# Two Winograd products of the gate projections moved ahead into the retention and attention phases, parked in DRAM and added back in the z phase

A Trainium2 kernel in Tile, reviewed for correctness before it was run.

## The reference

~~~python
import jax, jax.numpy as jnp
from jax import lax
import numpy as np
D_MODEL = 1024
BATCH = 1
SEQ = 1024
DEPTH = 1
N_META = 16
CHUNK = 128
META_PAD = CHUNK - N_META
RET_HEADS = 4
RET_DK = 128
RET_DV = 256
ATT_HEADS = 8
ATT_GROUPS = 2
ATT_HD = 128
WINDOW = 128
ROPE_THETA = 10000.0
EPS = 1e-6
NEG_INF = -1e30
RET_QK = RET_HEADS * RET_DK
RET_V = RET_HEADS * RET_DV
ATT_Q = ATT_HEADS * ATT_HD
ATT_KV = ATT_GROUPS * ATT_HD
IN_SPLIT = (RET_QK, RET_QK, RET_V, RET_V, ATT_Q, ATT_KV, ATT_KV, ATT_Q, D_MODEL, D_MODEL)
D_IN = 2 * RET_QK + 2 * RET_V + 2 * ATT_Q + 2 * ATT_KV + 2 * D_MODEL
kernel_name = "hybrid_retention_swa_encoder_block"
def _rms_norm(x, w):
    xf = x.astype(jnp.float32)
    y = xf * lax.rsqrt(jnp.mean(xf * xf, axis=-1, keepdims=True) + EPS)
    return (y * w.astype(jnp.float32)).astype(x.dtype)
def _split_in(z):
    parts = []
    start = 0
    for size in IN_SPLIT:
        parts.append(z[..., start:start + size])
        start += size
    return parts
def _rotary(t, pos):
    d = t.shape[-1]
    half = d // 2
    inv = ROPE_THETA ** (-jnp.arange(half, dtype=jnp.float32) * 2.0 / d)
    ang = pos[:, None] * inv[None, :]
    cos = jnp.cos(ang)[None, :, None, :]
    sin = jnp.sin(ang)[None, :, None, :]
    tf = t.astype(jnp.float32)
    t1, t2 = tf[..., :half], tf[..., half:]
    return jnp.concatenate([t1 * cos - t2 * sin, t2 * cos + t1 * sin], axis=-1)
def _pad_front(t):
    return jnp.pad(t, ((0, 0), (META_PAD, 0)) + ((0, 0),) * (t.ndim - 2))
def _retention_direction(q, k, v, log_gamma, strict):
    B, L, H, DK = q.shape
    DV = v.shape[-1]
    nc = L // CHUNK
    q = q.reshape(B, nc, CHUNK, H, DK)
    k = k.reshape(B, nc, CHUNK, H, DK)
    v = v.reshape(B, nc, CHUNK, H, DV)
    idx = jnp.arange(CHUNK, dtype=jnp.float32)
    rel = idx[:, None] - idx[None, :]
    vis = (rel > 0) if strict else (rel >= 0)
    decay = jnp.where(vis[None], jnp.exp(jnp.where(vis, rel, 0.0)[None] * log_gamma[:, None, None]), 0.0)
    s = jnp.einsum("bnihd,bnjhd->bnhij", q, k) * decay[None, None]
    inner = jnp.einsum("bnhij,bnjhv->bnihv", s, v)
    k_decay = jnp.exp((CHUNK - 1 - idx)[:, None] * log_gamma[None, :])
    kv = jnp.einsum("bnjhd,bnjhv->bnhdv", k * k_decay[None, None, :, :, None], v)
    chunk_decay = jnp.exp(CHUNK * log_gamma)[None, :, None, None]
    def step(state, kv_c):
        return chunk_decay * state + kv_c, state
    _, s_prev = lax.scan(step, jnp.zeros((B, H, DK, DV), jnp.float32), jnp.moveaxis(kv, 1, 0))
    s_prev = jnp.moveaxis(s_prev, 0, 1)
    q_decay = jnp.exp((idx + 1.0)[:, None] * log_gamma[None, :])
    cross = jnp.einsum("bnihd,bnhdv->bnihv", q * q_decay[None, None, :, :, None], s_prev)
    return (inner + cross).reshape(B, L, H, DV)
def _bidirectional_retention(q, k, v, log_gamma_f, log_gamma_b):
    fwd = _retention_direction(q, k, v, log_gamma_f, False)
    flip = lambda t: jnp.flip(t, axis=1)
    bwd = flip(_retention_direction(flip(q), flip(k), flip(v), log_gamma_b, True))
    return fwd + bwd
def _windowed_sink_attention(q, k, v, sink):
    B, Lp, H, hd = q.shape
    G = k.shape[2]
    R = H // G
    nb = Lp // CHUNK
    qb = q.reshape(B, nb, CHUNK, G, R, hd)
    def band(t):
        tp = jnp.pad(t, ((0, 0), (CHUNK, CHUNK), (0, 0), (0, 0))).reshape(B, nb + 2, CHUNK, G, hd)
        return jnp.concatenate([tp[:, :-2], tp[:, 1:-1], tp[:, 2:]], axis=2)
    kb, vb = band(k), band(v)
    km, vm = k[:, META_PAD:CHUNK], v[:, META_PAD:CHUNK]
    qpos = jnp.arange(Lp).reshape(nb, CHUNK)
    kpos = (jnp.arange(nb)[:, None] - 1) * CHUNK + jnp.arange(3 * CHUNK)[None, :]
    kp = kpos[:, None, :]
    ok = (jnp.abs(qpos[:, :, None] - kp) <= WINDOW) & (kp >= CHUNK) & (kp < Lp)
    scale = ATT_HD ** -0.5
    s_band = jnp.einsum("bnqgrd,bnkgd->bngrqk", qb, kb) * scale
    s_band = jnp.where(ok[None, :, None, None], s_band, NEG_INF)
    s_meta = jnp.einsum("bnqgrd,bmgd->bngrqm", qb, km) * scale
    s = jnp.concatenate([s_band, s_meta], axis=-1)
    sink_l = sink.astype(jnp.float32).reshape(G, R)[None, None, :, :, None, None]
    m = jnp.maximum(jnp.max(s, axis=-1, keepdims=True), sink_l)
    p = jnp.exp(s - m)
    p = p / (jnp.sum(p, axis=-1, keepdims=True) + jnp.exp(sink_l - m))
    o = (jnp.einsum("bngrqk,bnkgd->bnqgrd", p[..., :3 * CHUNK], vb)
         + jnp.einsum("bngrqm,bmgd->bnqgrd", p[..., 3 * CHUNK:], vm))
    return o.reshape(B, Lp, H, hd)
def _hybrid_layer(h, pre_w, w_in, dec_f, dec_b, ret_nw, w_rb, sink, w_ab, w_o, post_w):
    B, T, _ = h.shape
    u = _rms_norm(h, pre_w)
    z = u @ w_in
    rq, rk, rv, rg, aq, ak, av, ag, gr, ga = _split_in(z)
    pos = jnp.arange(T, dtype=jnp.float32)
    rq = _pad_front(_rotary(rq.reshape(B, T, RET_HEADS, RET_DK), pos))
    rk = _pad_front(_rotary(rk.reshape(B, T, RET_HEADS, RET_DK), pos) * (RET_DK ** -0.5))
    rv = _pad_front(rv.reshape(B, T, RET_HEADS, RET_DV).astype(jnp.float32))
    lg_f = jax.nn.log_sigmoid(dec_f.astype(jnp.float32))
    lg_b = jax.nn.log_sigmoid(dec_b.astype(jnp.float32))
    o_r = _bidirectional_retention(rq, rk, rv, lg_f, lg_b)[:, META_PAD:]
    mu = jnp.mean(o_r, axis=-1, keepdims=True)
    var = jnp.mean(jnp.square(o_r - mu), axis=-1, keepdims=True)
    o_r = ((o_r - mu) * lax.rsqrt(var + EPS)).reshape(B, T, RET_V)
    o_r = o_r * ret_nw.astype(jnp.float32) * jax.nn.silu(rg.astype(jnp.float32))
    y_r = o_r.astype(h.dtype) @ w_rb
    aq = _pad_front(_rotary(aq.reshape(B, T, ATT_HEADS, ATT_HD), pos))
    ak = _pad_front(_rotary(ak.reshape(B, T, ATT_GROUPS, ATT_HD), pos))
    av = _pad_front(av.reshape(B, T, ATT_GROUPS, ATT_HD).astype(jnp.float32))
    o_a = _windowed_sink_attention(aq, ak, av, sink)[:, META_PAD:].reshape(B, T, ATT_Q)
    o_a = o_a * jax.nn.silu(ag.astype(jnp.float32))
    y_a = o_a.astype(h.dtype) @ w_ab
    mix = jax.nn.sigmoid(gr) * y_r + jax.nn.sigmoid(ga) * y_a
    out = mix @ w_o
    return h + _rms_norm(out, post_w)
def setup_inputs(seed: int = 0) -> dict:
    key = jax.random.key(seed)
    ks = jax.random.split(key, 12)
    f32 = jnp.float32
    nrm = jax.random.normal
    base_decay = jnp.log(2.0 ** (5.0 + jnp.arange(RET_HEADS, dtype=f32)) - 1.0)
    return {
        "x": nrm(ks[0], (BATCH, SEQ, D_MODEL), f32),
        "meta_tokens": nrm(ks[1], (N_META, D_MODEL), f32),
        "pre_norm_w": 1.0 + 0.02 * nrm(ks[2], (DEPTH, D_MODEL), f32),
        "w_in": nrm(ks[3], (DEPTH, D_MODEL, D_IN), f32) * D_MODEL ** -0.5,
        "ret_decay_fwd": base_decay[None] + 0.1 * nrm(ks[4], (DEPTH, RET_HEADS), f32),
        "ret_decay_bwd": base_decay[None] + 0.1 * nrm(ks[5], (DEPTH, RET_HEADS), f32),
        "ret_norm_w": 1.0 + 0.02 * nrm(ks[6], (DEPTH, RET_V), f32),
        "w_ret_branch": nrm(ks[7], (DEPTH, RET_V, D_MODEL), f32) * RET_V ** -0.5,
        "attn_sink": 0.5 * nrm(ks[8], (DEPTH, ATT_HEADS), f32),
        "w_attn_branch": nrm(ks[9], (DEPTH, ATT_Q, D_MODEL), f32) * ATT_Q ** -0.5,
        "w_out": nrm(ks[10], (DEPTH, D_MODEL, D_MODEL), f32) * D_MODEL ** -0.5,
        "post_norm_w": 1.0 + 0.02 * nrm(ks[11], (DEPTH, D_MODEL), f32),
    }
def reference(x, meta_tokens, pre_norm_w, w_in, ret_decay_fwd, ret_decay_bwd, ret_norm_w,
              w_ret_branch, attn_sink, w_attn_branch, w_out, post_norm_w):
    B = x.shape[0]
    meta = jnp.broadcast_to(meta_tokens.astype(x.dtype)[None], (B, N_META, x.shape[-1]))
    h = jnp.concatenate([meta, x], axis=1)
    for layer in range(DEPTH):
        h = _hybrid_layer(h, pre_norm_w[layer], w_in[layer], ret_decay_fwd[layer], ret_decay_bwd[layer],
                          ret_norm_w[layer], w_ret_branch[layer], attn_sink[layer], w_attn_branch[layer],
                          w_out[layer], post_norm_w[layer])
    return h[:, N_META:]
_drawn_inputs = setup_inputs
def setup_inputs(seed=0):
    import zlib
    import numpy as np
    out = dict(_drawn_inputs(seed))
    spreads = {}
    factors = {}
    for name, (base, spread) in spreads.items():
        noise = np.random.default_rng([zlib.crc32(name.encode()), seed]).standard_normal(out[name].shape)
        drawn = base * np.exp(spread * noise) if base else spread * noise
        out[name] = __import__('jax').numpy.asarray(drawn.astype(out[name].dtype))
    for name, factor in factors.items():
        out[name] = (out[name] * factor).astype(out[name].dtype)
    return out
~~~

## The kernel before

This version passed the check below.

Parts that the change does not touch are left out, as marked.

~~~python
from contextlib import ExitStack
import concourse.bass as bass
import concourse.tile as tile
from concourse import mybir
from concourse._compat import with_exitstack
F32 = mybir.dt.float32
R = mybir.dt.float32r
AF = mybir.ActivationFunctionType
ALU = mybir.AluOpType
D = 1024
SEQ = 1024
NM = 16
T = NM + SEQ
P = 128
KT = D // P
NB = SEQ // P
NH = 4
EPS = 1e-6
SCALE = 128 ** -0.5
PIECES = [(0, 272), (272, 528), (528, 784), (784, 1040)]
HALVES = [(16, 528), (528, 1040)]
MW = 416
FILL = {**{h: (8, 8, 0, 8, 8, 8, 8, 0) for h in range(3)}, 3: (16, 16, 0, 16, 14, 10, 8, 0)}
N_GATE = 3
U_QK, U_V, U_G = 0, 4, 8
U_AK, U_AV, U_AQ, U_AG = 12, 13, 14, 18
U_GR, U_GA = 22, 26
def cols(c):
    return (0, NM) if c == 0 else (NM + P * (c - 1), NM + P * c)
@with_exitstack
def block_kernel(ctx: ExitStack, tc: tile.TileContext, xT, x, w_in, w_rb, w_ab, w_out, vecs, dec, sink,
                 post_w, rope, tab, out):
    nc = tc.nc
    PSUM = bass.MemoryType.PSUM
    keep = ctx.enter_context(tc.tile_pool(name="keep", bufs=1))
    w_stack = ExitStack()
    wp = w_stack.enter_context(tc.tile_pool(name="wp", bufs=1, side="right"))
    ps = ctx.enter_context(tc.tile_pool(name="ps", bufs=1, reuse_waits="tile", space=PSUM))
    dram = ctx.enter_context(tc.tile_pool(name="dram", bufs=1, space=bass.MemoryType.DRAM))
    banks = {"pj": 3, "p1": 2, "p2": 2, "p3": 1}
    def bank(tag, name):
        return ps.tile([P, 512], F32, tag=tag, bufs=banks[tag], name=name)
    pj, p1, p2, p3 = ((lambda name, tag=tag: bank(tag, name)) for tag in banks)
    oTr_d = dram.tile([KT, P, SEQ], F32, tag="oTr", name="oTr_d")
    oTa_d = dram.tile([KT, P, SEQ], F32, tag="oTa", name="oTa_d")
    mx_d = dram.tile([KT, P, SEQ], F32, tag="mx", name="mx_d")
    tg_d = dram.tile([2 * KT, P, SEQ], F32, tag="tg", name="tg_d")
    xs_d = {n: dram.tile([4, P, 512], F32, tag=f"xs{n}", name=f"xs{n}") for n in ("T1", "T2", "T3", "T4")}
    pre_d = {n: [dram.tile([P, 4, 512], F32, tag=f"pre{n}{s}", name=f"pre{n}{s}") for s in range(2)]
             for n in ("T1", "T2", "T3", "T4")}
    def mm3(o, ah, al, bh, bl, first, last, free_group=False):
        kw = {"skip_group_check": True} if free_group else {}
        nc.tensor.matmul(o, ah, bh, start=first, stop=False, **kw)
        nc.tensor.matmul(o, al, bh, start=False, stop=False, **kw)
        return nc.tensor.matmul(o, ah, bl, start=False, stop=last, **kw).ins
    def pool_hi(o, i):
        return nc.gpsimd.tensor_scalar(o, i, 1.0, 1.0, op0=ALU.mult, op1=ALU.mult).ins
    def dve_lo(o, i, hi):
        return nc.vector.tensor_tensor(o, i, hi.bitcast(F32), ALU.subtract).ins
    vec = keep.tile([P, 2 * KT], F32, name="vec")
    sinkc = keep.tile([P, 8], F32, name="sinkc")
    nsink = keep.tile([P, 8], F32, name="nsink")
    dtab = keep.tile([P, 28], F32, name="dtab")
    rcol = keep.tile([P, 9], F32, name="rcol")
    rbc = keep.tile([P, T], F32, name="rbc")
    rnw = keep.tile([P, KT], F32, name="rnw")
    mhalf = keep.tile([P, 16], F32, name="mhalf")
    nc.vector.memset(mhalf, -0.5)
    def load_w(src, u, act=False):
        hi, lo = [], []
        for s in range(2):
            raw = keep.tile([P, 4, 256], F32, tag="wr", bufs=2, name=f"wr{u}_{s}")
            nc.sync.dma_start(raw, src[u, :, 4 * s:4 * s + 4, :])
            h = wp.tile([P, 4, 256], R, tag="wh", bufs=4, name=f"wh{u}_{s}")
            l = wp.tile([P, 4, 256], R, tag="wl", bufs=4, name=f"wl{u}_{s}")
# ... lines 76 to 83 left out
    big = [[keep.tile([P, 4, T], R, name=f"big{i}_{s}") for i in range(2)] for s in range(2)]
    xh = [big[0][k // 4][:, k % 4] for k in range(KT)]
    xl = [big[1][k // 4][:, k % 4] for k in range(KT)]
    def proj(w, m0, a, b, name):
        wh, wl = w
        t = pj(name)
# ... lines 90 to 95 left out
    xm = wp.tile([P, KT, 2 * 32], R, name="xm")
    nc.vector.memset(xm.bitcast(F32), 0.0)
    def pack_meta():
        for i in range(2):
            for s in range(2):
                nc.vector.tensor_copy(xm[:, 4 * i:4 * i + 4, 32 * s:32 * s + NM], big[s][i][:, :, 0:NM].bitcast(F32))
    def projT(w, c, name, meta=None, between=None):
        wh, wl = w
        a, b = cols(c)
# ... lines 105 to 122 left out
    ra = ra_stack.enter_context(tc.tile_pool(name="ra", bufs=1, reuse_waits="tile"))
    ident = ra.tile([P, P], F32, name="ident")
    cr = ra.tile([P, T], F32, name="cr")
    sr = ra.tile([P, T], F32, name="sr")
    def rope_evac(t, a, b, o, nm):
        n = b - a
        m1 = ra.tile([P, 512], F32, tag="m1", bufs=2, name=f"m1_{nm}")
        m2 = ra.tile([P, 512], F32, tag="m2", bufs=2, name=f"m2_{nm}")
# ... lines 131 to 135 left out
    DT = ra.tile([P, NH, P], F32, name="DT")
    tabt = ra.tile([P, 3 * P + 5], F32, name="tabt")
    idx = tabt[:, 3 * P:3 * P + 5]
    mask = ra.tile([P, MW], F32, name="mask")
    warm = ra.tile([P, 1], F32, name="warm")
    ones, onef = (ra.tile([P, 2], t, name=n) for n, t in (("ones", R), ("onef", F32)))
    dect, neg, na, e, e2, s_, ss, acc, lg = (ra.tile([P, 8], F32, name=n) for n in (
        "dect", "neg", "na", "e", "e2", "s_", "ss", "acc", "lg"))
    ecst, ex = (ra.tile([P, 28], F32, name=n) for n in ("ecst", "ex"))
    ms, r2 = (ra.tile([P, 9], F32, name=n) for n in ("ms", "r2"))
    qd = ra.tile([P, 2 * NH, NB], F32, name="qd")
    kdr = ra.tile([P, 2 * NH, 9], F32, name="kdr")
# ... lines 148 to 176 left out
    def decay_table(hs):
        for h in hs:
            t = ra.tile([P, P], F32, tag="dd", bufs=2, name=f"dd{h}")
# ... lines 180 to 183 left out
    def evac_qk0(*pieces):
        if 0 not in qk:
            qk[0] = [], ra.tile([P, 4, 272], F32, tag="kp", bufs=2, name="kr0")
        q, kt = qk[0]
        for i in pieces:
# ... lines 189 to 191 left out
            else:
                o = ra.tile([P, 512], F32, tag="q", bufs=6, name=f"qr0_{i}")
# ... lines 194 to 196 left out
    with tc.tile_pool(name="setup", bufs=1, reuse_waits="tile") as st:
        xr = [st.tile([P, T], F32, tag="xr", bufs=KT, name=f"xr{k}") for k in range(KT)]
        wt = [], []
        raws = []
        for i in range(2):
            raws.append(keep.tile([P, 4, 256], F32, tag="wr", bufs=2, name=f"wr0_{i}"))
            for j, lst in enumerate(wt):
                lst.append(wp.tile([P, 4, 256], R, tag="wl" if j else "wh", bufs=4, name=f"w0_{i}_{j}"))
# ... lines 205 to 248 left out
        for k in range(KT):
# ... lines 250 to 272 left out
            squares.append(st.tile([P, T], F32, tag="sq", bufs=4, name=f"sq{k}"))
# ... lines 274 to 284 left out
        sqh, sql = (st.tile([P, T], R, name=n) for n in ("sqh", "sql"))
# ... lines 286 to 296 left out
        vmeta0 = ra.tile([P, 272], F32, tag="ak", bufs=2, name="vmeta0")[0:NM, 0:256]
# ... lines 298 to 315 left out
    def row_factors(cs):
        t = p1(f"rb{cs[0]}")
        base = cols(cs[0])[0]
        for c in cs:
            a, b = cols(c)
            n = b - a
            rw = ra.tile([P, P], F32, tag="rw", bufs=3, name=f"rw{c}")
# ... lines 323 to 339 left out
    va = va_stack.enter_context(tc.tile_pool(name="va", bufs=1, reuse_waits="tile"))
    vraw = va.tile([P, NB, 256], F32, name="vraw")
    vm = va.tile([P, 256], R, name="vm")
    vmt = va.tile([NM, 256], F32, name="vmt")
    r_stack = ExitStack()
    rp = r_stack.enter_context(tc.tile_pool(name="rp", bufs=1, reuse_waits="tile"))
    def gen_qk(h):
        w = load_w(w_in, U_QK + h)
        q, kt = [], ra.tile([P, 4, 272], F32, tag="kp", bufs=2, name=f"kr{h}")
        qk[h] = (q, kt)
        for i, (a, b) in enumerate(PIECES):
            t = yield from proj(w, P, a, b, f"pk{h}_{i}")
            rope_evac(t, a, b, kt[:, i], f"k{h}_{i}")
            yield
        for i, (a, b) in enumerate(HALVES):
            t = yield from proj(w, 0, a, b, f"pq{h}_{i}")
            o = ra.tile([P, 512], F32, tag="q", bufs=6, name=f"qr{h}_{i}")
            rope_evac(t, a, b, o, f"q{h}_{i}")
            q.append(o)
            yield
    pend = []
    def retention(h, fill):
        q, kt = qk[h]
        qh, ql = [], []
        for i in range(2):
            a = rp.tile([P, 512], R, tag="qh", bufs=2, name=f"qh{h}_{i}")
            b = rp.tile([P, 512], R, tag="ql", bufs=2, name=f"ql{h}_{i}")
            qh.append(a)
            ql.append(b)
        wv = wv0 if h == 0 else load_w(w_in, U_V + h)
        kvb = [None] + [rp.tile([P, 256], F32, tag="kvb", bufs=NB - 1, name=f"kvb{h}_{c}") for c in range(1, NB)]
        op = [rp.tile([P, 256], F32, tag="op", bufs=NB, name=f"op{h}_{c}") for c in range(NB)]
        vmeta = rp.tile([NM, 256], F32, tag="vmeta", bufs=2, name=f"vmeta{h}")
# ... lines 373 to 377 left out
        def ksl(c):
            if c == 0:
                return kt[:, 0, 0:NM]
            i = (c - 1) // 2
            o = P * ((c - 1) % 2) + (NM if i == 0 else 0)
            return kt[:, i, o:o + P]
        def stage1(c):
            n = NM if c == 0 else P
            pv = first.pop(0) if first else projT(wv, c, f"pv{h}_{c}", vmeta)
            vh = rp.tile([P, 256], R, tag="vh", bufs=4, name=f"vh{h}_{c}")
            vl = rp.tile([P, 256], R, tag="vl", bufs=4, name=f"vl{h}_{c}")
# ... lines 389 to 395 left out
            for d in ("f", "b"):
# ... lines 397 to 399 left out
                a = rp.tile([P, P], R, tag="kh" + d, bufs=2, name=f"kh{d}{h}_{c}")
                b = rp.tile([P, P], R, tag="kl" + d, bufs=2, name=f"kl{d}{h}_{c}")
# ... lines 402 to 406 left out
            if c > 0:
                sd = rp.tile([P, P], F32, tag="sd", bufs=3, name=f"sd{h}_{c}")
                a = rp.tile([P, P], R, tag="sh", bufs=3, name=f"sh{h}_{c}")
                b = rp.tile([P, P], R, tag="sl", bufs=3, name=f"sl{h}_{c}")
# ... lines 411 to 413 left out
                s = (a, b)
            st1[c] = (n, vh, vl, kd, s)
        def split_state(sr_, nm):
            a = rp.tile([P, 256], R, tag="Sh", bufs=2, name=f"Sh{nm}")
            b = rp.tile([P, 256], R, tag="Sl", bufs=2, name=f"Sl{nm}")
            state["S"] = pool_hi(a, sr_)
            dve_lo(b, sr_, a)
            return a, b
        def stage2(c):
            n, vh, vl, kd, s = st1.pop(c)
            if c > 0:
                fh, fl = state["fs"]
                pa = p3(f"pa{h}_{c}")
                mm3(pa[:, 0:256], s[0], s[1], vh, vl, True, True)
                mm3(pa[:, 256:512], qs(qh, c), qs(ql, c), fh, fl, True, True)
                o = op[c - 1]
                nc.scalar.activation(o, pa[:, 0:256], AF.Copy, scale=rcol[:, c:c + 1])
                nc.vector.scalar_tensor_tensor(o, pa[:, 256:512], qdf(h, c), o, op0=ALU.mult, op1=ALU.add)
            if kd:
                pk = p2(f"pkv{h}_{c}")
            if "f" in kd:
                a, b = kd["f"]
                mm3(pk[:, 0:256], a[0:n], b[0:n], vh[0:n], vl[0:n], True, True)
                new = rp.tile([P, 256], F32, tag="S", bufs=2, name=f"Sf{h}_{c}")
                if c == 0:
                    nc.vector.tensor_copy(new, pk[:, 0:256])
                else:
                    nc.vector.scalar_tensor_tensor(new, state["f"], cdf(h), pk[:, 0:256], op0=ALU.mult, op1=ALU.add)
                state["f"] = new
                state["fs"] = split_state(new, f"f{h}_{c}")
            if "b" in kd:
                a, b = kd["b"]
                mm3(pk[:, 256:512], a, b, vh, vl, True, True)
                nc.scalar.copy(kvb[c - 1], pk[:, 256:512])
        stage1(0)
        for i in range(2):
            pool_hi(qh[i], q[i])
            dve_lo(ql[i], q[i], qh[i])
        for c in range(9):
            if c < 8:
                stage1(c + 1)
            if c == 1:
                while pend:
                    pend.pop(0)()
            if h == 0 and c == 4:
                pins.extend((state["v"], state["vl"], state["S"]))
# ... lines 460 to 470 left out
        def finish(c):
# ... lines 472 to 475 left out
            if c % 2 == 0:
                ost[0] = rp.tile([P, 2, 256], F32, tag="ost", bufs=2, name=f"ost{h}_{c}")
# ... lines 478 to 484 left out
        for c in range(NB, 0, -1):
            o = op[c - 1]
            if c > 1:
                nxt = kvb[c - 1]
                if c < NB:
                    nxt = rp.tile([P, 256], F32, tag="S", bufs=2, name=f"Sb{h}_{c}")
# ... lines 491 to 498 left out
            bs = rp.tile([P, 6], F32, tag="bs", bufs=2, name=f"bs{h}_{c}")
            mv = rp.tile([P, 2], F32, tag="mv", bufs=2, name=f"mv{h}_{c}")
            rs = rp.tile([P, 1], F32, tag="rs", bufs=2, name=f"rs{h}_{c}")
# ... lines 502 to 518 left out
        pend.extend([lambda: finish(2), lambda: finish(1)])
    def filler(gens):
        def it():
            for g in gens:
                yield from g
        i = it()
        def fill(n=1):
            for _ in range(n):
                next(i, None)
        def drain():
            for _ in i:
                pass
# ... lines 531 to 533 left out
    def gen_aq(hp, i):
# ... lines 535 to 538 left out
        for e_ in range(2):
            t = yield from proj(wq[hp], P * e_, a, b, f"paq{hp}_{i}{e_}")
            o = ra.tile([P, 512], F32, tag="q", bufs=6, name=f"aq{hp}_{i}{e_}")
# ... lines 542 to 546 left out
    def gen_ak(g):
        if not wak:
            wak.append(load_w(w_in, U_AK))
        kh, kl = (ra.tile([P, 4, 272], R, tag="kp", bufs=2, name=f"kT{s}{g}") for s in "hl")
        kT[g] = (kh, kl)
        for i, (a, b) in enumerate(PIECES):
            t = yield from proj(wak[0], P * g, a, b, f"pak{g}_{i}")
            o = ra.tile([P, 272], F32, tag="ak", bufs=2, name=f"akr{g}_{i}")
# ... lines 555 to 563 left out
    SUMS = ("T1", (0, 0), (0, 1), (0, 0)), ("T3", (0, 1), (1, 1), (0, 1)), ("T2", (1, 1), (1, 1), (0, 0)), (
        "T4", (1, 0), (1, 0), (1, 1))
    def sums_of_x(pool):
        x = {}
        def load(k):
            for i, j in ((0, 0), (0, 1), (1, 1), (1, 0)):
                x[k, i, j] = t = pool.tile([P, 512], F32, tag="xs", bufs=11, name=f"xs{i}{j}{k}")
# ... lines 571 to 577 left out
        def store(k):
            for n, o, a, b in SUMS:
                nc.sync.dma_start(xs_d[n][k], x[k, *o])
        load(0)
        for k in range(6):
            if k < 3:
                load(k + 1)
            if k < 4:
                make(k)
            if 0 < k < 5:
                store(k - 1)
            yield
    def pre_split(k, tile_, src):
        x = {}
        for i, j in ((0, 0), (0, 1), (1, 1), (1, 0)):
            x[i, j] = t = gtile(f"w{i}{j}{k}")
            src(t, 4 * i + k, j)
        for n, o, a, b in SUMS:
            nc.vector.tensor_tensor(x[o], x[a], x[b], ALU.subtract)
            h, l = (tile_(f"w{n}{k}{e_}", s, R) for s, e_ in enumerate("hl"))
            nc.scalar.copy(h, x[o])
            nc.sync.dma_start(pre_d[n][0][:, k], h.bitcast(F32))
            dve_lo(l, x[o], h)
            nc.sync.dma_start(pre_d[n][1][:, k], l.bitcast(F32))
    def gen_gate(u):
        w = load_w(w_in, U_GR + u)
        for a, b in HALVES:
            for e_ in range(2):
                t = yield from proj(w, P * e_, a, b, f"pgt{u}_{a}{e_}")
                o = ra.tile([P, 512], F32, tag="m1", bufs=2, name=f"gt{u}_{a}{e_}")
                nc.vector.tensor_tensor(o, t, rbc[:, a:b], ALU.mult)
                nc.scalar.activation(o, o, AF.Tanh, scale=0.5)
                nc.sync.dma_start(tg_d[2 * u + e_, :, a - NM:b - NM], o)
                yield
    with tc.issue_after(normed):
        evac_qk0(2)
        decay_table((0,))
        evac_qk0(3, 5)
    for h in range(NH):
        fill, drain = filler([*([gen_qk(h + 1)] if h < 3 else [gen_ak(0), gen_aq(0, 0), gen_gate(7)])])
        if h == 0:
            with tc.issue_after(normed):
                nc.vector.tensor_tensor(qd, rcol[:, 1:9].unsqueeze(1).to_broadcast([P, 2 * NH, NB]),
                                        dtab[:, 8:16].unsqueeze(2).to_broadcast([P, 2 * NH, NB]), ALU.mult)
        with tc.issue_after(rotated):
            retention(h, fill)
            drain()
    while pend:
        pend.pop(0)()
    r_stack.close()
    half = [slice(NM, NM + 512), slice(NM + 512, T)]
    B = {"B11": [big[s][0][:, :, half[0]] for s in range(2)], "T1": [big[s][0][:, :, half[1]] for s in range(2)],
         "B21": [big[s][1][:, :, half[0]] for s in range(2)], "B22": [big[s][1][:, :, half[1]] for s in range(2)]}
    PROD = {1: ("A11", "B11"), 2: ("A12", "B21"), 3: ("S4", "B22"), 4: ("A22", "T4"), 5: ("S1", "T1"),
            6: ("S2", "T2"), 7: ("S3", "T3")}
    free = ["pj"] * 3
    POST = {2: (0, 0), 7: (1, 1), 3: (0, 1), 4: (1, 0)}
    last = "o", 3, 4
    sub, mul, add = ALU.subtract, ALU.mult, ALU.add
    def stage(name, j=0, dt=F32):
        return (yp if j else lp).tile([P, 512], dt, tag=f"sg{int(j)}", bufs=8 if j else 7, name=name)
    def gtile(name):
        return gp.tile([P, 512], F32, tag="g", bufs=6, name=name)
    def split_b(n, k, src):
        h, l = B[n]
        nc.scalar.copy(h[:, k], src)
        dve_lo(l[:, k], src, h[:, k])
    class Phase:
        def __init__(self, nm, seq, load, post, fetch=None, apart=(), early=()):
            self.nm, self.seq, self.load, self.post, self.fetch = nm, seq, load, post, fetch
            self.apart, self.early = apart, early
            self.raw, self.s, self.ops, self.u = {}, {}, {}, {}
            self.cur = None
        def block(self, u, n):
            i, j = int(n[1]) - 1, int(n[2]) - 1
            if (u, j) not in self.raw:
                self.load(self.raw_tile(u, j), u, j)
            return self.raw[u, j][:, :, P * i:P * i + P]
        def raw_tile(self, u, j):
            t = (lp if u % 2 else keep).tile([P, 4, 256], F32, tag="wr", bufs=2, name=f"wr{self.nm}{u}_{j}")
            self.raw[u, j] = t
            return t
        def split(self, u, p, src):
            h, l = (lp.tile([P, 4, P], R, tag=t, bufs=LEAD, name=f"{t}{self.nm}{u}_{p}") for t in ("lh", "ll"))
            nc.scalar.copy(h, src)
            dve_lo(l, src, h)
            self.ops[u, p] = h, l
        def prepare(self, u, p):
            if self.cur is not None and u // 2 != self.cur:
                self.raw = {}
            self.cur = u // 2
            g = nc.vector.tensor_tensor
            if self.fetch and p in POST and u not in self.early:
                self.fetch(u, *POST[p])
            if p in (1, 2, 4):
                self.split(u, p, self.block(u, PROD[p][0]))
            elif p == 7:
                t = lp.tile([P, 4, P], F32, tag="st", bufs=3, name=f"st{self.nm}{u}S3")
                g(t, self.block(u, "A11"), self.block(u, "A21"), sub)
                self.split(u, 7, t)
            elif p == 5:
                t = self.s[u] = lp.tile([P, 4, P], F32, tag="st", bufs=3, name=f"st{self.nm}{u}S")
                g(t, self.block(u, "A21"), self.block(u, "A22"), add)
                self.split(u, 5, t)
                g(t, t, self.block(u, "A11"), sub)
            elif p == 6:
                t = self.s[u]
                self.split(u, 6, t)
                if u in self.early:
                    del self.s[u]
                else:
                    g(t, self.block(u, "A12"), t, sub)
            elif u in self.early:
                t = lp.tile([P, 4, P], F32, tag="st", bufs=3, name=f"st{self.nm}{u}S4")
                g(t, self.block(u, "A21"), self.block(u, "A22"), add)
                g(t, t, self.block(u, "A11"), sub)
                g(t, self.block(u, "A12"), t, sub)
                self.split(u, 3, t)
            else:
                self.split(u, 3, self.s.pop(u))
        def product(self, u, p):
            if (self.nm, u, p) == last:
                return self.last_product(u, p)
            st = self.u.setdefault(u, {})
            at = {1: "X", 6: "X", 7: "W" if u in self.apart else "X", 5: "Y", 3: "V" if u in self.early else "Y", 2: "Z",
                  4: "W" if u in self.apart else "X"}[p]
            new = at not in st
            if new:
                b = free.pop(0)
                st[at] = bank(b, f"b{self.nm}{u}_{p}"), b
            t = st[at][0]
            h, l = self.ops.pop((u, p))
# ... lines 710 to 713 left out
        def last_product(self, u, p):
# ... lines 715 to 717 left out
            for a in (0, 256):
                t = bank(free.pop(0), f"b{self.nm}{u}_{p}_{a}")
                s = slice(a, a + 256)
                for k in range(4):
                    mm3(t[:, 0:256], h[:, k], l[:, k], bh[:, k, s], bl[:, k, s], k == 0, k == 3)
                with tc.high_priority(200):
                    nc.vector.tensor_tensor(o[:, s], o[:, s], t[:, 0:256], ALU.add)
                    o_tail(o, a)
        def combine(self, u, p, st):
            def new(tag):
                return (lp if tag == "c1" else yp).tile([P, 512], F32, tag=tag, bufs=2, name=f"{tag}{self.nm}{u}")
            def copy(tag):
                st[tag] = new(tag)
                nc.scalar.copy(st[tag], st["X"][0])
            def plus(o, i, at):
                nc.vector.tensor_tensor(o, i, st[at][0], add)
                return o
            def done(at):
                free.append(st[at][1])
            apart, early = u in self.apart, u in self.early
            if p == 1:
                copy("c1")
            elif p == 2:
                self.post(u, 0, 0, plus(st["c1"], st["c1"], "Z"))
                done("Z")
            elif p == 6:
                copy("u2")
                if apart:
                    done("X")
                    st["u3"] = plus(new("u3"), st["u2"], "W")
                if early:
                    plus(st["u2"], st["u2"], "V")
                    done("V")
                    self.post(u, 0, 1, plus(st["u2"], st["u2"], "Y"))
            elif p == 7 and not apart:
                copy("u3")
                if (self.nm, u) == last[:2]:
                    done("X")
            elif p == 3 and not early:
                self.post(u, 0, 1, plus(new("c5") if apart else st["u2"], st["u2"], "Y"))
                done("Y")
            elif p == 4 and apart:
                self.post(u, 1, 0, plus(st["u2"], st["u2"], "W"))
                done("W")
            elif p == 4:
                self.post(u, 1, 0, st["X"][0], new("c5"))
                done("X")
            if "u3" in st and "Y" in st and "c22" not in st:
                st["c22"] = plus(new("c5") if (self.nm, u) == last[:2] else st["u3"], st["u3"], "Y")
                self.post(u, 1, 1, st["c22"])
                if early:
                    done("Y")
    LEAD = 6
    ORDER = (1, 5, 6, 2, 7, 3, 4)
    def sequence(n, first=ORDER):
        if n % 2:
            l, o = sequence(n - 1, first), [(n - 1, p) for p in ORDER]
            return l[:14] + o[:5] + l[14:15] + o[5:] + l[15:]
        return [(u + e_, p) for u in range(0, n, 2) for p in (ORDER if u else first) for e_ in range(2)]
# ... lines 777 to 779 left out
    def get_sum(n):
        for k in range(4):
            t = stage(f"x{n}{k}", n in ("T2", "T3"))
            nc.sync.dma_start(t, xs_d[n][k])
            split_b(n, k, t)
    def refill(nm, src):
        x = {}
        def load(i, j):
            def f():
                for k in range(4):
# ... lines 790 to 792 left out
        def minus(o, a, b):
            nc.vector.tensor_tensor(x[*o], x[*a], x[*b], sub)
        def plain(n, i, j):
            def f():
                for k in range(4):
                    split_b(n, k, x[i, j, k])
            return f
        def t1():
            for k in range(4):
                minus((0, 0, k), (0, 1, k), (0, 0, k))
                split_b("T1", k, x[0, 0, k])
        def t2():
            for k in range(4):
                minus((0, 0, k), (1, 1, k), (0, 0, k))
                split_b("T2", k, x[0, 0, k])
        def t3():
            for k in range(4):
                minus((0, 1, k), (1, 1, k), (0, 1, k))
        def b21():
            for k in range(4):
                split_b("B21", k, x[1, 0, k])
                minus((0, 0, k), (1, 0, k), (0, 0, k))
        def got(n):
            return lambda: get_pre(n)
        if nm == "a":
            return {-16: [load(0, 0)], -14: [load(1, 1)], -13: [plain("B11", 0, 0)], -11: [got("T1")],
                    -10: [load(1, 0)], -9: [got("T2")], -7: [plain("B21", 1, 0)], -5: [got("T3")],
                    -3: [plain("B22", 1, 1)], -1: [got("T4")]}
        return {-16: [load(0, 0), load(0, 1)], -14: [load(1, 1)], -13: [plain("B11", 0, 0)], -11: [t1],
                -10: [load(1, 0)], -9: [t2, t3], -7: [b21], -5: [plain("T3", 0, 1)], -3: [plain("B22", 1, 1)],
                -1: [plain("T4", 0, 0)]}
    def run(phases):
        jobs = [(ph, u, p) for ph, _ in phases for u, p in ph.seq]
        hooks, i = {}, 0
        for ph, src in phases:
            i += len(ph.seq)
            if src:
                hooks.update({i + j: f for j, f in refill(ph.nm, src).items()})
        for k in range(4):
            hooks[10 * k + 30] = [lambda k=k: pre_split(k, stage, act_src(w_out))]
        n = 0
        for i, (ph, u, p) in enumerate(jobs):
            while n < min(i + LEAD, len(jobs)):
                q, u_, p_ = jobs[n]
                q.prepare(u_, p_)
# ... lines 838 to 840 left out
            for f in hooks.get(i, ()):
                f()
    def w_loader(src, u0=None):
        def load(t, u, j):
            nc.sync.dma_start(t, src[u0[u] if u0 else u, :, 4 * j:4 * j + 4, :])
        return load
# ... lines 847 to 850 left out
    late, fetched = [], {}
    def z_fetch(u, i, j):
        if u < 8:
            d = (oTr_d if u < 4 else oTa_d)[2 * (u % 4) + i, :, 512 * j:512 * j + 512]
            v = gtile(f"v{u}{i}{j}")
            nc.sync.dma_start(v, d)
            fetched[u, i, j] = v, d
    def z_post(u, i, j, o, to=None):
        s = slice(512 * j, 512 * j + 512)
        to = o if to is None else to
# ... lines 861 to 877 left out
    def y_fetch(br):
        def fetch(u, i, j):
            s = slice(512 * j, 512 * j + 512)
            g = gtile(f"tg{br}_{u}{i}{j}")
# ... lines 882 to 888 left out
    def y_post(br):
        def post(u, i, j, o, to=None):
            s = slice(512 * j, 512 * j + 512)
            to = o if to is None else to
# ... lines 893 to 913 left out
    def o_post(u, i, j, o, to=None):
# ... lines 915 to 918 left out
        if r not in rows:
            rows[r] = (gp.tile([P, 3], F32, tag="ms2", bufs=4, name=f"ms2_{r}"), [], [])
            if u == 3:
                xres[i] = (lp if i else keep).tile([P, 4, 256], F32, tag="wr", bufs=2, name=f"xres{i}")
# ... lines 923 to 933 left out
    def square(r, m2, c, o):
# ... lines 935 to 937 left out
        if not m1:
            m1.append(gp.tile([P, 1], F32, tag="ms1", bufs=4, name=f"ms1_{r}"))
# ... lines 940 to 942 left out
    def o_out(r):
        m2, parts, (m1,) = rows[r]
        nc.gpsimd.tensor_tensor(m1, m1, mhalf[:, 0:1], ALU.pow)
        for s, to, o in parts:
            if r in (2, 3):
                nc.vector.scalar_tensor_tensor(to, to, m1, o[:, s], op0=ALU.mult, op1=ALU.add)
                nc.sync.dma_start(out[P * r:P * r + P, s], to)
                continue
            nc.vector.scalar_tensor_tensor(to, o, m1, pw[:, s], op0=ALU.mult, op1=ALU.mult)
            nc.gpsimd.dma_start(out[P * r:P * r + P, s], to, accum_op=ALU.add)
    def o_tail(o, a):
        m2, parts, _ = rows[3]
        s = slice(a, a + 256)
        square(3, m2, 2 * (a // 256), o[:, s])
        nc.vector.tensor_tensor(o[:, s], o[:, s], pw[:, s], mul)
        if a:
            parts.append((slice(0, 512), o, xres[1]))
            o_out(3)
    seq = [(u, p) for p in (1, 7, 5, 6, 2, 3, 4) for u in (0, 1)]
    seq += [(2, 1), (2, 5), (3, 1), (2, 6), (3, 5), (2, 2), (2, 7), (3, 6), (2, 4), (3, 7), (2, 3), (3, 2), (3, 3),
            (3, 4)]
    gates = [U_G + u for u in range(4)] + [U_AG + u for u in range(4)] + [U_GR + u for u in range(8)]
    ph_o = Phase("o", seq, o_load, o_post, apart=(0, 1))
    steps = run([(Phase("z", sequence(16 - N_GATE, (1, 3, 2, 5, 6, 7, 4)), w_loader(w_in, gates), z_post, z_fetch,
                        early=(0, 1)),
                  act_src(oTr_d)),
                 (Phase("r", sequence(4), w_loader(w_rb), y_post(0), y_fetch(0)), act_src(oTa_d)),
                 (Phase("a", sequence(4), w_loader(w_ab), y_post(1), y_fetch(1)), act_src(w_out)),
                 (ph_o, None)])
    a_stack = ExitStack()
    ap = a_stack.enter_context(tc.tile_pool(name="ap", bufs=1, reuse_waits="tile"))
    pm = [ap.tile([P, 256], R, name=f"pm{i}") for i in range(2)]
    for t in (vm, pm[0], pm[1]):
        nc.vector.memset(t.bitcast(F32), 0.0)
    def gen_av():
        w = load_w(w_in, U_AV)
        for c in range(9):
            mt = None if c else vmt
            t = projT(w, c, f"pav{c}", mt)
            if c == 0:
                nc.scalar.activation(mt, mt, AF.Copy, scale=rcol[0:NM, 0:1])
                nc.vector.tensor_copy(vm[0:NM], mt)
                nc.vector.tensor_copy(vm[32:32 + NM], mt)
                dve_lo(vm[64:64 + NM], mt, vm[0:NM])
            else:
                nc.scalar.activation(vraw[:, c - 1], t[:, 0:256], AF.Copy, scale=rcol[:, c:c + 1])
            if c % 2 == 0:
                yield
    scored, softmax = [], []
    def attention(hp, fill):
# ... lines 993 to 998 left out
        def vsplit(b):
            a_ = ap.tile([P, P], R, tag="vh", bufs=4, name=f"vh{hp}_{b}")
            b_ = ap.tile([P, P], R, tag="vl", bufs=4, name=f"vl{hp}_{b}")
# ... lines 1002 to 1005 left out
        def stage1(n):
# ... lines 1007 to 1022 left out
            nm_ = ap.tile([P, 2], F32, tag="nm", bufs=3, name=f"nm{hp}_{n}")
            den = ap.tile([P, 2], F32, tag="den", bufs=3, name=f"den{hp}_{n}")
            es = ap.tile([P, 2], F32, tag="es", bufs=3, name=f"es{hp}_{n}")
            pt = []
            for e_ in range(2):
                hd = 2 * hp + e_
                qr = aq[hp][e_, i][:, o0:o0 + P]
                a_ = ap.tile([P, P], R, tag="qh", bufs=3, name=f"aqh{hd}_{n}")
                b_ = ap.tile([P, P], R, tag="ql", bufs=3, name=f"aql{hd}_{n}")
# ... lines 1032 to 1035 left out
                p = ap.tile([P, 400], F32, tag="p", bufs=4, name=f"p{hd}_{n}")
# ... lines 1037 to 1053 left out
        def stage2(n):
# ... lines 1055 to 1067 left out
            ah = ap.tile([P, 512], R, tag="pah", bufs=2, name=f"pah{hp}_{n}")
            al = ap.tile([P, 512], R, tag="pal", bufs=2, name=f"pal{hp}_{n}")
# ... lines 1070 to 1078 left out
            if len(blocks) > 2:
                bh_ = ap.tile([P, 256], R, tag="pbh", bufs=1, name=f"pbh{hp}_{n}")
                bl_ = ap.tile([P, 256], R, tag="pbl", bufs=1, name=f"pbl{hp}_{n}")
# ... lines 1082 to 1085 left out
        def stage3(n):
# ... lines 1087 to 1091 left out
            if n % 2 == 0:
                oa[0] = ap.tile([P, 2, 256], F32, tag="oa", bufs=2, name=f"oa{hp}_{n}")
# ... lines 1094 to 1099 left out
        for n in range(NB):
# ... lines 1101 to 1110 left out
            if hp == 0 and n < 6:
                next(sums)
            if n >= NB - 2:
                yield
            stage3(n)
    xs_stack = ExitStack()
    sums = sums_of_x(xs_stack.enter_context(tc.tile_pool(name="xs", bufs=1, reuse_waits="tile")))
    for _ in gen_av():
        pass
    def x_to_out():
        xs = xs_stack.enter_context(tc.tile_pool(name="xo", bufs=1, reuse_waits="tile"))
        for r in (0, 1, 4, 5, 6, 7):
            t = xs.tile([P, D], F32, tag="xo", bufs=2, name=f"xo{r}")
            nc.sync.dma_start(t, x[P * r:P * r + P])
            nc.sync.dma_start(out[P * r:P * r + P], t)
    def fills(hp):
        l = [gen_aq(hp, 1)]
        if hp == 2:
            l.insert(0, gen_ak(1))
        if hp < 3:
            l.append(gen_aq(hp + 1, 0))
        else:
            l += [gen_gate(6), gen_gate(5)]
        return l
    del wak[:]
    for hp in range(4):
        fill, drain = filler(fills(hp))
        if hp == 2:
            fill(4 * KT)
        i = attention(hp, fill)
        if hp < 3:
            for _ in i:
                pass
            drain()
        if hp == 0:
            for _ in sums:
# ... lines 1147 to 1149 left out
        if hp == 2:
            xs_stack.close()
    next(i)
    w_stack.close()
    lp = ctx.enter_context(tc.tile_pool(name="lp", bufs=1, reuse_waits="tile", side="right"))
# ... lines 1155 to 1168 left out
    yp, gp, yt = (ctx.enter_context(tc.tile_pool(name=n, bufs=1, reuse_waits="tile")) for n in ("yp", "gp", "yt"))
    for n in ("T2", "T3", "T4"):
        B[n] = [yt.tile([P, 4, 512], R, name=f"{n}{s}")[:, :, :] for s in range(2)]
# ... lines 1172 to 1222 left out
_OUT = ((SEQ, D), "float32")
def kernel(**inputs):
# ... lines 1225 to 1229 left out
    for name, a in arrange(inputs).items():
        arrays[f"in_{name}_dram"] = a
        args.append(nc.dram_tensor(f"in_{name}_dram", a.shape, mybir.dt.from_np(a.dtype), kind="ExternalInput").ap())
    args.append(nc.dram_tensor("out_0_dram", _OUT[0], mybir.dt.from_np(np.dtype(_OUT[1])), kind="ExternalOutput").ap())
# ... lines 1234 to 1238 left out
~~~

## The change

The z phase forms each gate unit from seven Winograd products. Products 2 and 3 need only the second K half of x, which is already resident. The change computes product 2 for units 2–7 and products 2 and 3 for units 8–15 as filler for TensorE during retention and the last attention pair, and stores them in `e_d`. The z phase drops those jobs, loads the stored results and adds them in `combine`. It replaces the direct projections of three gate units, so all 16 units now go through the z phase, and the refill of the B operands for the next phase is re-timed for the shorter job list.

~~~diff
--- before.py
+++ after.py
@@ -19,10 +19,10 @@
 SCALE = 128 ** -0.5
 PIECES = [(0, 272), (272, 528), (528, 784), (784, 1040)]
 HALVES = [(16, 528), (528, 1040)]
 MW = 416
-FILL = {**{h: (8, 8, 0, 8, 8, 8, 8, 0) for h in range(3)}, 3: (16, 16, 0, 16, 14, 10, 8, 0)}
-N_GATE = 3
+FILL = {**{h: (8, 8, 0, 8, 8, 8, 8, 0) for h in range(3)}, 3: (14, 14, 0, 8, 6, 6, 8, 0)}
+PRE = {u: (2, 3) if u > 7 else (2,) for u in range(2, 16)}
 U_QK, U_V, U_G = 0, 4, 8
 U_AK, U_AV, U_AQ, U_AG = 12, 13, 14, 18
 U_GR, U_GA = 22, 26
 def cols(c):
@@ -44,8 +44,9 @@
     oTr_d = dram.tile([KT, P, SEQ], F32, tag="oTr", name="oTr_d")
     oTa_d = dram.tile([KT, P, SEQ], F32, tag="oTa", name="oTa_d")
     mx_d = dram.tile([KT, P, SEQ], F32, tag="mx", name="mx_d")
     tg_d = dram.tile([2 * KT, P, SEQ], F32, tag="tg", name="tg_d")
+    e_d = {(u, p): dram.tile([P, 512], F32, tag=f"e{u}{p}", name=f"e{u}_{p}") for u in PRE for p in PRE[u]}
     xs_d = {n: dram.tile([4, P, 512], F32, tag=f"xs{n}", name=f"xs{n}") for n in ("T1", "T2", "T3", "T4")}
     pre_d = {n: [dram.tile([P, 4, 512], F32, tag=f"pre{n}{s}", name=f"pre{n}{s}") for s in range(2)]
              for n in ("T1", "T2", "T3", "T4")}
     def mm3(o, ah, al, bh, bl, first, last, free_group=False):
@@ -357,9 +358,9 @@
             rope_evac(t, a, b, o, f"q{h}_{i}")
             q.append(o)
             yield
     pend = []
-    def retention(h, fill):
+    def retention(h, fill, between):
         q, kt = qk[h]
         qh, ql = [], []
         for i in range(2):
             a = rp.tile([P, 512], R, tag="qh", bufs=2, name=f"qh{h}_{i}")
@@ -432,9 +433,12 @@
             if kd:
                 pk = p2(f"pkv{h}_{c}")
             if "f" in kd:
                 a, b = kd["f"]
-                mm3(pk[:, 0:256], a[0:n], b[0:n], vh[0:n], vl[0:n], True, True)
+                forward = mm3(pk[:, 0:256], a[0:n], b[0:n], vh[0:n], vl[0:n], True, True)
+                if h and c < 4:
+                    with tc.issue_after(forward):
+                        between(h // 3 + 1)
                 new = rp.tile([P, 256], F32, tag="S", bufs=2, name=f"Sf{h}_{c}")
                 if c == 0:
                     nc.vector.tensor_copy(new, pk[:, 0:256])
                 else:
@@ -598,30 +602,56 @@
             nc.scalar.copy(h, x[o])
             nc.sync.dma_start(pre_d[n][0][:, k], h.bitcast(F32))
             dve_lo(l, x[o], h)
             nc.sync.dma_start(pre_d[n][1][:, k], l.bitcast(F32))
-    def gen_gate(u):
-        w = load_w(w_in, U_GR + u)
-        for a, b in HALVES:
-            for e_ in range(2):
-                t = yield from proj(w, P * e_, a, b, f"pgt{u}_{a}{e_}")
-                o = ra.tile([P, 512], F32, tag="m1", bufs=2, name=f"gt{u}_{a}{e_}")
-                nc.vector.tensor_tensor(o, t, rbc[:, a:b], ALU.mult)
-                nc.scalar.activation(o, o, AF.Tanh, scale=0.5)
-                nc.sync.dma_start(tg_d[2 * u + e_, :, a - NM:b - NM], o)
-                yield
+    gates = [U_G + u for u in range(4)] + [U_AG + u for u in range(4)] + [U_GR + u for u in range(8)]
+    def gen_pre(u):
+        g = nc.vector.tensor_tensor
+        n = P * len(PRE[u])
+        raw = [keep.tile([P, 4, 256], F32, tag="wr", bufs=2, name=f"we{u}_{j}") for j in range(len(PRE[u]))]
+        for j, t in enumerate(reversed(raw)):
+            nc.sync.dma_start(t[:, :, 0:n], w_in[gates[u], :, 4 - 4 * j:8 - 4 * j, 0:n])
+        t = raw[-1]
+        if n > P:
+            v = t[:, :, P:n]
+            g(v, raw[0][:, :, P:n], v, ALU.add)
+            g(v, v, raw[0][:, :, 0:P], ALU.subtract)
+            g(v, t[:, :, 0:P], v, ALU.subtract)
+        h = wp.tile([P, 4, 256], R, tag="wh", bufs=4, name=f"weh{u}")[:, :, 0:n]
+        l = wp.tile([P, 4, 256], R, tag="wl", bufs=4, name=f"wel{u}")[:, :, 0:n]
+        nc.scalar.copy(h, t[:, :, 0:n])
+        dve_lo(l, t[:, :, 0:n], h)
+        for p in PRE[u]:
+            b = pj(f"pe{u}_{p}")
+            m = slice(P * (p - 2), P * (p - 1))
+            c = slice(NM + 512 * (p - 2), NM + 512 * (p - 1))
+            for k in range(4):
+                mm3(b, h[:, k, m], l[:, k, m], xh[4 + k][:, c], xl[4 + k][:, c], k == 0, k == 3, True)
+                if k < 3:
+                    yield
+            o = ra.tile([P, 512], F32, tag="m1", bufs=2, name=f"e{u}_{p}")
+            nc.scalar.copy(o, b)
+            nc.sync.dma_start(e_d[u, p], o)
+            yield
+    def pieces(gen, n):
+        for _ in range(n):
+            yield next(gen)
+    def all_pre():
+        for u in PRE:
+            yield from gen_pre(u)
+    pre = all_pre()
     with tc.issue_after(normed):
         evac_qk0(2)
         decay_table((0,))
         evac_qk0(3, 5)
     for h in range(NH):
-        fill, drain = filler([*([gen_qk(h + 1)] if h < 3 else [gen_ak(0), gen_aq(0, 0), gen_gate(7)])])
+        fill, drain = filler([*([gen_qk(h + 1)] if h < 3 else [gen_ak(0), pieces(pre, 16), gen_aq(0, 0)])])
         if h == 0:
             with tc.issue_after(normed):
                 nc.vector.tensor_tensor(qd, rcol[:, 1:9].unsqueeze(1).to_broadcast([P, 2 * NH, NB]),
                                         dtab[:, 8:16].unsqueeze(2).to_broadcast([P, 2 * NH, NB]), ALU.mult)
         with tc.issue_after(rotated):
-            retention(h, fill)
+            retention(h, fill, filler([pieces(pre, (0, 4, 4, 8)[h])])[0])
             drain()
     while pend:
         pend.pop(0)()
     r_stack.close()
@@ -642,12 +672,13 @@
         h, l = B[n]
         nc.scalar.copy(h[:, k], src)
         dve_lo(l[:, k], src, h[:, k])
     class Phase:
-        def __init__(self, nm, seq, load, post, fetch=None, apart=(), early=()):
-            self.nm, self.seq, self.load, self.post, self.fetch = nm, seq, load, post, fetch
+        def __init__(self, nm, seq, load, post, fetch=None, apart=(), early=(), pre={}):
+            self.nm, self.load, self.post, self.fetch, self.pre = nm, load, post, fetch, pre
+            self.seq = [(u, p) for u, p in seq if p not in pre.get(u, ())]
             self.apart, self.early = apart, early
-            self.raw, self.s, self.ops, self.u = {}, {}, {}, {}
+            self.raw, self.s, self.ops, self.u, self.e = {}, {}, {}, {}, {}
             self.cur = None
         def block(self, u, n):
             i, j = int(n[1]) - 1, int(n[2]) - 1
             if (u, j) not in self.raw:
@@ -666,10 +697,17 @@
             if self.cur is not None and u // 2 != self.cur:
                 self.raw = {}
             self.cur = u // 2
             g = nc.vector.tensor_tensor
-            if self.fetch and p in POST and u not in self.early:
-                self.fetch(u, *POST[p])
+            made = {1: 2, 6: 3}.get(p)
+            if made not in self.pre.get(u, ()):
+                made = None
+            for q in (p, made):
+                if self.fetch and q in POST and u not in self.early:
+                    self.fetch(u, *POST[q])
+            if made:
+                self.e[u, made] = gtile(f"e{u}{made}")
+                nc.sync.dma_start(self.e[u, made], e_d[u, made])
             if p in (1, 2, 4):
                 self.split(u, p, self.block(u, PROD[p][0]))
             elif p == 7:
                 t = lp.tile([P, 4, P], F32, tag="st", bufs=3, name=f"st{self.nm}{u}S3")
@@ -682,9 +720,9 @@
                 g(t, t, self.block(u, "A11"), sub)
             elif p == 6:
                 t = self.s[u]
                 self.split(u, 6, t)
-                if u in self.early:
+                if u in self.early or 3 in self.pre.get(u, ()):
                     del self.s[u]
                 else:
                     g(t, self.block(u, "A12"), t, sub)
             elif u in self.early:
@@ -736,8 +774,16 @@
                 free.append(st[at][1])
             apart, early = u in self.apart, u in self.early
             if p == 1:
                 copy("c1")
+                e = self.e.pop((u, 2), None)
+                if e is not None:
+                    nc.vector.tensor_tensor(st["c1"], st["c1"], e, add)
+                    self.post(u, 0, 0, st["c1"])
+            elif p == 6 and (u, 3) in self.e:
+                st["u2"] = new("u2")
+                plus(st["u2"], self.e.pop((u, 3)), "X")
+                self.post(u, 0, 1, plus(st["u2"], st["u2"], "Y"))
             elif p == 2:
                 self.post(u, 0, 0, plus(st["c1"], st["c1"], "Z"))
                 done("Z")
             elif p == 6:
@@ -764,9 +810,9 @@
                 done("X")
             if "u3" in st and "Y" in st and "c22" not in st:
                 st["c22"] = plus(new("c5") if (self.nm, u) == last[:2] else st["u3"], st["u3"], "Y")
                 self.post(u, 1, 1, st["c22"])
-                if early:
+                if early or 3 in self.pre.get(u, ()):
                     done("Y")
     LEAD = 6
     ORDER = (1, 5, 6, 2, 7, 3, 4)
     def sequence(n, first=ORDER):
@@ -813,8 +859,12 @@
                 split_b("B21", k, x[1, 0, k])
                 minus((0, 0, k), (1, 0, k), (0, 0, k))
         def got(n):
             return lambda: get_pre(n)
+        if nm == "z":
+            return {-16: [load(0, 0), load(0, 1)], -13: [load(1, 1)], -11: [plain("B22", 1, 1)],
+                    -9: [plain("B11", 0, 0)], -7: [t1, load(1, 0)], -5: [t2, t3], -4: [b21], -3: [plain("T3", 0, 1)],
+                    -1: [plain("T4", 0, 0)]}
         if nm == "a":
             return {-16: [load(0, 0)], -14: [load(1, 1)], -13: [plain("B11", 0, 0)], -11: [got("T1")],
                     -10: [load(1, 0)], -9: [got("T2")], -7: [plain("B21", 1, 0)], -5: [got("T3")],
                     -3: [plain("B22", 1, 1)], -1: [got("T4")]}
@@ -960,12 +1010,11 @@
             o_out(3)
     seq = [(u, p) for p in (1, 7, 5, 6, 2, 3, 4) for u in (0, 1)]
     seq += [(2, 1), (2, 5), (3, 1), (2, 6), (3, 5), (2, 2), (2, 7), (3, 6), (2, 4), (3, 7), (2, 3), (3, 2), (3, 3),
             (3, 4)]
-    gates = [U_G + u for u in range(4)] + [U_AG + u for u in range(4)] + [U_GR + u for u in range(8)]
     ph_o = Phase("o", seq, o_load, o_post, apart=(0, 1))
-    steps = run([(Phase("z", sequence(16 - N_GATE, (1, 3, 2, 5, 6, 7, 4)), w_loader(w_in, gates), z_post, z_fetch,
-                        early=(0, 1)),
+    steps = run([(Phase("z", sequence(16, (1, 3, 2, 5, 6, 7, 4)), w_loader(w_in, gates), z_post, z_fetch,
+                        early=(0, 1), pre=PRE),
                   act_src(oTr_d)),
                  (Phase("r", sequence(4), w_loader(w_rb), y_post(0), y_fetch(0)), act_src(oTa_d)),
                  (Phase("a", sequence(4), w_loader(w_ab), y_post(1), y_fetch(1)), act_src(w_out)),
                  (ph_o, None)])
@@ -1129,9 +1178,9 @@
             l.insert(0, gen_ak(1))
         if hp < 3:
             l.append(gen_aq(hp + 1, 0))
         else:
-            l += [gen_gate(6), gen_gate(5)]
+            l.append(pre)
         return l
     del wak[:]
     for hp in range(4):
         fill, drain = filler(fills(hp))
~~~

## The check

The check is the build for the chip, then a run in the instruction-level simulator with its race detector on. The run must end, and the outputs must be finite and agree with the reference within bounds. The ways it can end:

A. it passes
B. a data race: two accesses to the same memory (SBUF, PSUM or DRAM) that nothing orders, a PSUM bank conflict among them
C. a semaphore race: a wait that different increments can meet, or an increment or clear that is not ordered with a wait and can change what the wait sees
D. deadlock or hang: instructions wait on each other for ever, whether the build finds the cycle, the simulator stops, or the run times out
E. NaN or inf turns up in an output or on the way
F. wrong values: finite, but they differ from the reference by more than the check allows
G. a read of memory that was never written or still holds another tile's data, or an access out of bounds
H. the build refuses the kernel: no space, an operand or instruction that the hardware rules do not allow, or a check of the builder such as low-precision accumulation
I. the chip stops the program with an error

## The review, before the run

**Algebra.** In `gen_pre`, `raw[-1]` holds K blocks 4:8, so its columns are A12|A22. `raw[0]` holds A11|A21. The three DVE operations turn A22 into A12 − (A21 + A22 − A11) = S4. Product 2 is A12 with `xh[4+k]` over columns 16:528 (B21). Product 3 is S4 over 528:1040 (B22). Both match `PROD`. With n = 128 only the written columns are read.

**Combine.** C11 = c1 + e. C12 = e3 + X + Y after product 6, with X = P1+P6 and Y = P5, since 5 precedes 6 in `ORDER`. C22 comes at product 7, and Y is then freed by `3 in self.pre.get(u, ())`. X is freed at product 4 and Z is never opened, so `free` is drained less than before. `self.s[u]` is deleted where S4 is no longer needed.

**Generator counts.** There are 6 + 16 = 22 products at 4 yields each, so 88.
- Retention takes 0+4+4+8 through `between`: four calls of 1, 1 and 2.
- The h = 3 filler takes 16, leaving 56, which is units 9–15.
- The last attention pair now has 16+56 = 72 steps where it had 16+64 = 80, so an unchanged fill schedule that finished before still finishes before `w_stack.close()`.
- `pieces` uses `next`, so dropping it does not close `pre`.

**Refill hooks.** z has 14+36+40 = 90 jobs. The last ten are products 1,1,5,5,6,6,7,7,4,4 of units 14 and 15.
- B11 is rewritten at −9, after (15,1).
- T1 is rewritten at −7, after (15,5).
- T2 is rewritten at −5, after (15,6).
- T3 is rewritten at −3 and T4 at −1, each after its last reader.
- B22 at −11 and B21 at −4 have had no reader since units 7 and 1.
- `load(1, 0)` at −7 precedes `b21` at −4.
- The hooks fall at 74–89 and `pre_split` at 30–60, so none is overwritten.

**wh/wl slots (4 each), the least trusted place.** In retention, `wv` holds two and the q/k weights two; `weh` is a fifth.
- If stage 2 precedes the fill, the second q/k half waits until the pre-product's k = 3 matmul behind `forward` of c = 3.
- If the fill comes first, `weh` waits for `wv`, and later `pj` tiles wait behind `b`.
- Neither closes a cycle as long as retention itself takes no `pj` bank.
- The body of `projT` is not shown.
- At h = 3, if retention reads the new `FILL` row (the lines that read it are not shown), its first two entries give 14+14 = 28 fill steps.

**Other rings.**
- `wr` (2): units 8–15 need both slots; the earlier raw tile is released by its own split.
- `m1` (2): `weh` is released by matmuls, not by the evacuation, so a late `m1` does not block weights.
- `g` (6): the lookahead can now ask for 8 (3,3,4,4 plus two pairs of v and e). Allocation follows job order and so does consumption, so the extras only wait. The prepare of (2,1) comes at job 9, after job 8 has already needed `yp`, which opens with `gp`.

**Ordering.** `e_d` is written and read through Tile tiles, so the DRAM read after write is tracked. `xh[4+k]` stays unchanged until the refill. `issue_after(forward)` adds edges only from an earlier matmul to later ones.

**PSUM.** Each pre-product owns a whole bank, with start at k = 0 and stop at k = 3. This satisfies the bank-wide clearing that the Trainium skill's PSUM page describes. The additions use at most one PSUM operand each.

**Numerics.** The hi/lo scheme is the same three-matmul split. Units 13–15 now carry Winograd rounding, as the other thirteen already did.

**Space.** No new SBUF tag. The DRAM additions are 22 tiles of 256 KiB.

Chances: A 78%, B 2%, C 1%, D 10%, E 1%, F 4%, G 1%, H 3%, I 0%.

Forecast: A.

## The result

The version produced NaN or inf.

~~~text
NonfiniteError: e14_2_88 has 65536 nan elements, 100%
~~~

## The repair

A later version passed the same check. Against the failing version:

~~~diff
--- before.py
+++ after.py
@@ -14,19 +14,19 @@
 P = 128
 KT = D // P
 NB = SEQ // P
 NH = 4
 EPS = 1e-6
 SCALE = 128 ** -0.5
 PIECES = [(0, 272), (272, 528), (528, 784), (784, 1040)]
 HALVES = [(16, 528), (528, 1040)]
 MW = 416
-FILL = {**{h: (8, 8, 0, 8, 8, 8, 8, 0) for h in range(3)}, 3: (14, 14, 0, 8, 6, 6, 8, 0)}
+FILL = {**{h: (8, 8, 0, 8, 8, 8, 8, 0) for h in range(3)}, 3: (16, 16, 0, 14, 10, 8, 8, 0)}
 PRE = {u: (2, 3) if u > 7 else (2,) for u in range(2, 16)}
 U_QK, U_V, U_G = 0, 4, 8
 U_AK, U_AV, U_AQ, U_AG = 12, 13, 14, 18
 U_GR, U_GA = 22, 26
 def cols(c):
     return (0, NM) if c == 0 else (NM + P * (c - 1), NM + P * c)
 @with_exitstack
 def block_kernel(ctx: ExitStack, tc: tile.TileContext, xT, x, w_in, w_rb, w_ab, w_out, vecs, dec, sink,
                  post_w, rope, tab, out):
~~~

## Why

**The fault.** The filler of the last attention pair is given fewer steps than its generators need, and nothing drains it afterwards. So `gen_pre` never stores the products of units 14 and 15, and the z phase reads `e_d` tiles that were never written.

**Steps needed.**
- `gen_pre` yields four times per product: three times after k = 0, 1, 2 and once after `nc.sync.dma_start(e_d[u, p], o)`. `PRE` names 6 + 16 = 22 products, so 88 steps.
- In retention, `between` takes (0, 4, 4, 8) = 16 and `pieces(pre, 16)` takes 16 more. `drain()` closes that filler at every h. These 32 steps finish units 2 to 7 and unit 8.
- The last pair's filler is `[gen_aq(hp, 1)]` followed by `pre`. The body of `proj` is not printed. `fill(4 * KT)` at `hp` = 2, where `gen_ak(1)` with its four pieces comes first in the filler, suggests eight steps per piece, so `gen_aq` takes 16. The need is 16 + 56 = 72.

**Steps given.**
- The main loop says `if hp < 3:` before its `drain()`. At `hp` = 3 there is only `next(i)`, then `w_stack.close()`, so that filler runs only as often as the schedule calls it.
- The changed row is `3: (14, 14, 0, 8, 6, 6, 8, 0)`, which sums to 56. The old row summed to 80, exactly 16 + 64 for `gen_aq` and two gates.
- Of the 56, 16 go to `gen_aq` and 40 to `pre`. Forty steps are ten products: units 9 to 13. The 16 steps left over are products 2 and 3 of units 14 and 15.

**The message.** In the z phase, `prepare(14, 1)` sets `made` to 2 and runs `nc.sync.dma_start(self.e[u, made], e_d[u, made])`. That read comes before the ones for (15, 2), (14, 3) and (15, 3). The source has 128 × 512 = 65536 elements and the name `e14_2`. The simulator fills unwritten memory with NaN, hence 100%. The SBUF tile in `gen_pre` shares that name pattern, but it is never reached for unit 14, and the z-phase copy is named `e142`. So the named tensor is the DRAM tile.

**The repair.** Only `FILL` row 3 changes, to `(16, 16, 0, 14, 10, 8, 8, 0)`, which sums to 72. That is exactly the need, and because the store comes before the last yield, the 72nd step writes the last tile. This is a cure, since the missing products are now computed and stored. The total is what matters for this fault. How the steps are spread over the trips sets the order in which the code emits them, and no run above separates the two.

**Not settled.** The lines that read `FILL` are left out. If retention uses the same row, the sum cannot matter there, because `drain()` follows. The exact agreement of 56, 72 and the named tile supports the reading above. The balance is still kept by hand: the next change of step counts can break it again. A check before `w_stack.close()` that `pre` is exhausted would expose it at build time (not run).

## On a chip

Yes, by the code: the matmuls and stores of the moved products for units 14 and 15 are never emitted, so `combine` would add whatever DRAM bytes lie in `e_d` into those two gate units. Depending on those bytes, the output could be finite but wrong rather than NaN; no run on a chip is shown.

## The review in hindsight

The review reached the decisive number and then did not use it: "The last attention pair now has 16+56 = 72 steps where it had 16+64 = 80, so an unchanged fill schedule that finished before still finishes before `w_stack.close()`." The schedule was not unchanged. The first hunk of the diff replaces row 3 of `FILL`, and adding up both rows gives 80 before and 56 after. The old sum equals the old need exactly, which suggests that the row is a budget.

The review even took "14+14 = 28 fill steps" from the new row, but placed it in retention, where `drain()` makes the total harmless. The printed `if hp < 3:` shows the one pair without a drain. Setting 72 against 56 would have named units 14 and 15 before any run.

The 88-step count, the 56 steps left over and the algebra of `gen_pre` were right. E was given 1%.

## What to carry to other kernels

When generators are stepped by a hand-written table, sum the table and compare it with the generators' total yields, above all where no drain follows. Redo that sum whenever either side changes, and read the table as the diff leaves it. Here a generator that stopped short raised no error when the kernel was built: the missing stores showed up only as NaN in a DRAM tile that a later phase read.
